# A change to a kernel

A Trainium2 kernel in Tile. Each change is traced through the code before it is run; then its result is given, and at the end why.

## The inputs

From the reference program:

~~~python
D_MODEL = 1024
BATCH = 1
SEQ = 1024
DEPTH = 2
GRID_W = 64
CTX_LEN = 256
N_MIXERS = 2
N_A = (DEPTH + N_MIXERS - 1) // N_MIXERS
N_B = DEPTH // N_MIXERS
LAST_CTX_READER = (DEPTH - 1) - ((DEPTH - 1) % N_MIXERS)
ALPHA = (2 * DEPTH) ** 0.25
BETA = (8 * DEPTH) ** -0.25
GLA_HEADS = 4
GLA_DK = D_MODEL // 2
GLA_DV = D_MODEL
GLA_DK_HEAD = GLA_DK // GLA_HEADS
GLA_DV_HEAD = GLA_DV // GLA_HEADS
GLA_RANK = 16
GLA_GATE_NORM = 16.0
GLA_CHUNK = GRID_W
GLA_Q_SCALE = GLA_DK_HEAD ** -0.5
GLA_CTX_COLS = GLA_DK + GLA_DV + 2 * GLA_RANK
GLA_IN = GLA_CTX_COLS + GLA_DK + GLA_DV
GM_WIDTH = 3 * D_MODEL
GM_GROUPS = 4
GM_CHUNK = 128
GM_ROWS_PER_CHUNK = GM_CHUNK // GRID_W
FFN_HIDDEN = -(-8 * D_MODEL // (3 * 256)) * 256
kernel_name = 'hybrid_gla_gmlp_prefix_dit'
_drawn_inputs = setup_inputs
def setup_inputs(seed: int = 0) -> dict:
    key = jax.random.key(seed)
    ks = jax.random.split(key, 24)
    D = D_MODEL
    def nrm(k, shape, s):
        return jax.random.normal(k, shape, jnp.float32) * s
    return {
        'x': nrm(ks[0], (BATCH, SEQ, D), 1.0),
        'c': nrm(ks[1], (BATCH, D), 1.0),
        'ctx': nrm(ks[2], (BATCH, CTX_LEN, D), 1.0),
        'c_ctx': nrm(ks[3], (D,), 1.0),
        'mod_w': nrm(ks[4], (DEPTH, D, 6 * D), 0.5 * D ** -0.5),
        'mod_b': nrm(ks[5], (DEPTH, 6 * D), 0.02),
        'ln_g': 1.0 + nrm(ks[6], (DEPTH, 2, D), 0.02),
        'ln_b': nrm(ks[7], (DEPTH, 2, D), 0.02),
        'gla_w_in': nrm(ks[8], (N_A, D, GLA_IN), D ** -0.5),
        'gla_w_decay': nrm(ks[9], (N_A, 2, GLA_RANK, GLA_DK), GLA_RANK ** -0.5),
        'gla_b_decay': 1.0 + nrm(ks[10], (N_A, 2, GLA_DK), 0.1),
        'gla_norm_g': 1.0 + nrm(ks[11], (N_A, GLA_DV_HEAD), 0.02),
        'gla_w_out': nrm(ks[12], (N_A, GLA_DV, D), BETA * GLA_DV ** -0.5),
        'gm_w_in': nrm(ks[13], (N_B, D, 2 * GM_WIDTH), D ** -0.5),
        'gm_ln_g': 1.0 + nrm(ks[14], (N_B, GM_WIDTH), 0.02),
        'gm_ln_b': nrm(ks[15], (N_B, GM_WIDTH), 0.02),
        'gm_w_s': nrm(ks[16], (N_B, GM_GROUPS, GM_CHUNK, GM_CHUNK), GM_CHUNK ** -0.5),
        'gm_b_s': 1.0 + nrm(ks[17], (N_B, GM_CHUNK, GM_GROUPS), 0.02),
        'gm_w_out': nrm(ks[18], (N_B, GM_WIDTH, D), BETA * GM_WIDTH ** -0.5),
        'ffn_w_gate': nrm(ks[19], (DEPTH, D, FFN_HIDDEN), D ** -0.5),
        'ffn_w_up': nrm(ks[20], (DEPTH, D, FFN_HIDDEN), D ** -0.5),
        'ffn_w_down': nrm(ks[21], (DEPTH, FFN_HIDDEN, D), BETA * FFN_HIDDEN ** -0.5),
    }
def setup_inputs(seed=0):
    import zlib
    import numpy as np
    out = dict(_drawn_inputs(seed))
    spreads = {}
    factors = {'ctx': 6.738,
     'c_ctx': 8.0,
     'mod_b': 4.215,
     'gla_w_decay': 4.64,
     'gla_b_decay': 8.0,
     'gla_norm_g': 39.487,
     'gm_ln_g': 47.88,
     'gm_ln_b': 50.073,
     'gm_b_s': 51.106}
    for name, (base, spread) in spreads.items():
        noise = np.random.default_rng([zlib.crc32(name.encode()), seed]).standard_normal(out[name].shape)
        drawn = base * np.exp(spread * noise) if base else spread * noise
        out[name] = __import__('jax').numpy.asarray(drawn.astype(out[name].dtype))
    for name, factor in factors.items():
        out[name] = (out[name] * factor).astype(out[name].dtype)
    return out
~~~

## The kernel

This version passes the check below. Parts that the changes do not touch are left out, as marked.

~~~python
import math
from contextlib import ExitStack
import concourse.bass as bass
import concourse.tile as tile
from concourse import mybir
from concourse._compat import with_exitstack
F32 = mybir.dt.float32
F32R = mybir.dt.float32r
U32 = mybir.dt.uint32
NOSYNC = mybir.DependencyInfo(mybir.DependencyClass.NoSync, mybir.DependencyReason.DATA)
AF = mybir.ActivationFunctionType
ALU = mybir.AluOpType
P = 128
D = 1024
NF = D // P
T = 1024
NT = T // P
LC = 256
NH = 4
DKH = 128
DVH = 256
RANK = 16
GATE_NORM = 16.0
CTX_COLS = 512 + 1024 + 32
HID = 2816
NHID = HID // P
GMW = 3072
NGM = GMW // P
GMG = 4
DEPTH = 2
ALPHA = (2 * DEPTH) ** 0.25
Q_SCALE = DKH ** -0.5
LN_EPS = 1e-5
RMS_EPS = 1e-6
FB = 6
NV = (3, 7)
FS = 2
FR = 10
BG = 2
EARLY = 4
# ... lines 41 to 47 stand in the diff
AHEAD = 17
LEAD = 3
LEADV = 2
# ... lines 51 to 57 stand in the diff
    tc: tile.TileContext,
    x, c, ctx_in, c_ctx, mod_w, mod_b, ln_g, ln_b,
    gla_w_in, gla_w_decay, gla_b_decay, gla_norm_g, gla_w_out,
    gm_w_in, gm_ln_g, gm_ln_b, gm_w_s, gm_b_s, gm_w_out,
    ffn_w_gate, ffn_w_up, ffn_w_down,
    cst, tri, msk,
    out,
):
    nc = tc.nc
    V = nc.vector
    S = nc.scalar
    G = nc.gpsimd
    PSUM = bass.MemoryType.PSUM
    DRAM = bass.MemoryType.DRAM
    cp = ctx.enter_context(tc.tile_pool(name="cp", bufs=1))
    rp = ctx.enter_context(tc.tile_pool(name="rp", bufs=6))
    wp = ctx.enter_context(tc.tile_pool(name="wp", bufs=6))
    zp = ctx.enter_context(tc.tile_pool(name="zp", bufs=33))
    sp = ctx.enter_context(tc.tile_pool(name="sp", bufs=8))
    kp = ctx.enter_context(tc.tile_pool(name="kp", bufs=7))
    tpool = ctx.enter_context(tc.tile_pool(name="tp", bufs=10))
    pm = ctx.enter_context(tc.tile_pool(name="pm", bufs=4, space=PSUM))
    pa = ctx.enter_context(tc.tile_pool(name="pa", bufs=4, space=PSUM))
    dr = ctx.enter_context(tc.tile_pool(name="dr", bufs=1, space=DRAM))
    cnt = [0]
    def nm(s):
        cnt[0] += 1
        return f"{s}_{cnt[0]}"
    def R(shape=(P, D), dt=F32):
        return rp.tile(list(shape), dt, tag="r", name=nm("raw"))
    def W(shape, dt=F32R):
        return wp.tile(list(shape), dt, tag="w", name=nm("w"))
    def Z(shape=(P, D), dt=F32, name="z"):
        return zp.tile(list(shape), dt, tag="z", name=nm(name))
    def SS(shape=(P, 512), dt=F32, name="s"):
        return sp.tile(list(shape), dt, tag="s", name=nm(name))
    def KK(shape=(P, P), dt=F32, name="k"):
        return kp.tile(list(shape), dt, tag="k", name=nm(name))
    def TT(n=8, name="t"):
        return tpool.tile([P, n], F32, tag="t", name=nm(name))
    def PM(shape=(P, 512)):
        return pm.tile(list(shape), F32, tag="pm", name=nm("pm"))
    def PA(shape=(P, 512)):
        return pa.tile(list(shape), F32, tag="pa", name=nm("pa"))
    def f32(ap):
        return ap.bitcast(F32)
    def sub_lo(lo, src, hi):
        V.tensor_tensor(out=lo, in0=src, in1=f32(hi), op=ALU.subtract)
    def mm3(ps, lhs, rhs, first, last):
        nc.tensor.matmul(ps, lhsT=lhs[0], rhs=rhs[0], start=first, stop=False)
        nc.tensor.matmul(ps, lhsT=lhs[0], rhs=rhs[1], start=False, stop=False)
        nc.tensor.matmul(ps, lhsT=lhs[1], rhs=rhs[0], start=False, stop=last)
    def mmf(ps, lhsT, rhs, first=True, last=True):
        nc.tensor.matmul(ps, lhsT=lhsT, rhs=rhs, start=first, stop=last)
# ... lines 112 to 126 left out
    ps = PA()
# ... lines 128 to 132 left out
    V.tensor_scalar(norm_col, norm_col, -0.5, None, op0=ALU.mult)
    def ada_acc(i, n):
        acc = Z(name="ada")
        brow = R()
        nc.sync.dma_start(brow[0:1, :], mod_b[i:i + 1, n * D:(n + 1) * D])
        for kt in range(NF):
            sc = cols0[:, 2 * kt:2 * kt + 1]
            raw = R()
            nc.sync.dma_start(raw, mod_w[i, kt * P:(kt + 1) * P, n * D:(n + 1) * D])
            if kt == 0:
                V.tensor_scalar(acc, raw, sc, None, op0=ALU.mult)
                V.tensor_tensor(out=acc[0:1, :], in0=acc[0:1, :], in1=brow[0:1, :], op=ALU.add)
            else:
                V.scalar_tensor_tensor(acc, raw, sc, acc, op0=ALU.mult, op1=ALU.add)
            if kt < NF - 1:
                yield
        return acc
    box = {}
    pending = []
    def background(steps):
        for _ in range(steps):
            if not pending:
                return
            try:
                next(pending[0])
            except StopIteration:
                pending.pop(0)
    def ada_col(acc, dst):
        ps = PA()
        for f in range(NF):
            mmf(ps[:, f:f + 1], acc[:, f * P:(f + 1) * P], ones[:, 0:1])
        V.tensor_copy(dst, ps[:, 0:NF])
    def ada_row(key, i, n):
        acc = yield from ada_acc(i, n)
        d = dr.tile([1, D], F32, name="row_" + key)
        for hh in range(2):
            sl = slice(hh * 512, (hh + 1) * 512)
            ps = PA()
            mmf(ps, ones, acc[:, sl])
            row = SS(name="grow")
            S.copy(row[0:1, :], ps[0:1, :])
            nc.sync.dma_start(d[:, sl], row[0:1, :])
        box[key] = d[0, :]
# ... lines 176 to 178 left out
    def next_cols(key, i, s, li, n_sh, n_sc):
        Sc, Bc = col_tile("S" + key), col_tile("B" + key)
# ... lines 181 to 183 left out
        V.tensor_scalar(Sc, Sc, 1.0, None, op0=ALU.add)
        t = TT(name="lb")
        o = 48 + (i * 2 + s) * 8
        V.tensor_tensor(out=t[:, 0:NF], in0=cols1[:, o:o + 8], in1=Sc, op=ALU.mult)
        V.tensor_tensor(out=Bc, in0=Bc, in1=t[:, 0:NF], op=ALU.add)
        V.scalar_tensor_tensor(Sc, Sc, -0.5, cols1[:, 32 + o:40 + o], op0=ALU.mult, op1=ALU.mult)
        box[key] = (Sc, Bc)
# ... lines 191 to 193 left out
    for n in range(2):
        rows, sums = PM(), Z((P, 2, 512), name="ada")
        for kt in range(NF):
            raw = R()
            nc.sync.dma_start(raw, mod_w[0, kt * P:(kt + 1) * P, n * D:(n + 1) * D])
            mmf(rows[0:2, :], cols0[:, 2 * kt:2 * kt + 2], raw[:, 0:512], kt == 0, kt == NF - 1)
            for cond in range(2):
                sc = cols0[:, 2 * kt + cond:2 * kt + cond + 1]
                if kt == 0:
                    V.tensor_scalar(sums[:, cond, :], raw[:, 512:1024], sc, None, op0=ALU.mult)
                else:
                    V.scalar_tensor_tensor(sums[:, cond, :], raw[:, 512:1024], sc, sums[:, cond, :],
                                           op0=ALU.mult, op1=ALU.add)
        mrow = SS(name="mrow")
        S.copy(mrow[0:2, :], rows[0:2, :])
        ps = PA((P, NF, 2))
# ... lines 210 to 213 left out
        for cond in range(2):
            V.tensor_tensor(out=(B0, S0)[n][cond], in0=ps[:, :, cond], in1=cols0[:, 18 + n * 8:26 + n * 8], op=ALU.add)
            if n == 1:
                V.tensor_scalar(S0[cond], S0[cond], 1.0, None, op0=ALU.add)
# ... lines 218 to 223 left out
    ps = PA()
    nc.tensor.transpose(ps[:, 0:112], vec1[0:112, :], ident[0:112, 0:112])
    V.tensor_copy(cols1, ps[:, 0:112])
    def new_a(half):
        return [[Z((P, 2, 512), F32R, "a") for _ in range(4)] for _ in range(2)]
    def make_a(src, Sc, Bc, dst, n):
        w = n * P
        for f in range(NF):
            ps = PA((P, w))
            for t in range(n):
                nc.tensor.transpose(ps[:, t * P:(t + 1) * P], src[t][:, f * P:(f + 1) * P], ident)
            av = SS((P, w), name="av")
            S.activation(av, ps, AF.Identity, scale=Sc[:, f:f + 1], bias=Bc[:, f:f + 1])
            hi, lo = dst(f)
            V.tensor_copy(hi, av)
            V.tensor_tensor(out=lo, in0=av, in1=f32(hi), op=ALU.subtract)
    A = [None, None]
    def a_dst(half):
        return lambda f: (A[half][0][f // 2][:, f % 2, :], A[half][1][f // 2][:, f % 2, :])
# ... lines 243 to 247 left out
    def a_dst2(tp):
        half, o = tp // 2, (tp % 2) * 256
        return lambda f: tuple(A[half][p][f // 2][:, f % 2, o:o + 256] for p in range(2))
    def load2(src, tp):
        ts = []
# ... lines 253 to 271 left out
    def w_col(w, c0):
        raw = R((P, NF, P))
        nc.sync.dma_start(raw, w[:, c0:c0 + P].rearrange("(k p) c -> p k c", p=P))
        hi, lo = W((P, NF, P)), W((P, NF, P))
# ... lines 276 to 278 left out
    def w_blk(w, c0):
        his, los = [], []
        for g in range(2):
# ... lines 282 to 284 left out
            hi, lo = W((P, 4, 256)), W((P, 4, 256))
# ... lines 286 to 290 left out
    def w_down(w, j, grow, after=None, early=False):
        raw = Z(name="wraw") if early else R()
        load = nc.sync.dma_start(raw, w[j * P:(j + 1) * P, :])
        if early:
            queue_after(load, after)
        G.tensor_tensor(out=raw, in0=raw, in1=grow, op=ALU.mult)
        hi, lo = Z(dt=F32R, name="wd"), Z(dt=F32R, name="wd") if early else W((P, D))
        queue_after(S.copy(hi, raw), after)
        sub_lo(lo, raw, hi)
        return hi, lo
    def queue_after(ins, after):
        if after is not None:
            tc.add_manual_dep(ins.ins, after.ins.name, NOSYNC, reason="slot order")
        return ins
# ... lines 305 to 331 left out
    def load_set(name, after):
        pre = S.preload_act_table_set(name)
        tc.add_manual_dep(pre.ins, after.ins.name, NOSYNC, reason="table set")
# ... lines 335 to 339 left out
    raw = R((P, NF, 32))
# ... lines 341 to 349 left out
        V.tensor_tensor(out=dst[64:96, :], in0=ps[64:96, :], in1=f32(dst[64:96, :]), op=ALU.subtract)
# ... lines 351 to 354 left out
    for half in range(2):
        ps = PM()
# ... lines 357 to 374 left out
    raw = R()
# ... lines 376 to 382 left out
    KQ = {}
    def qk_proj(c0, scale, key, half, ctile=None):
        tiles = KQ.setdefault(key, [None] * 4)
        for q in range(2):
            tiles[half * 2 + q] = Z((P, NH, 256), name=key)
        for h in range(NH):
# ... lines 389 to 391 left out
            for q in range(2):
                dst = tiles[half * 2 + q][:, h, :]
                src = ps[:, q * 256:(q + 1) * 256]
# ... lines 395 to 427 left out
    for _ in qk_proj(0, 1.0, "k", 1, kc):
        background(BG)
    ps = PM((P, LC))
    proj_col(ps, wa_v, ac_rhs)
    stack(ASC, ps, LC)
    for _ in v_proj(1, True):
        background(BG)
    def gates(d, stk, o):
        ps = PM()
# ... lines 437 to 439 left out
        after_set(S.activation(u, u, AF.Exp, scale=-1.0), expln)
        S.activation(u, u, AF.Ln, bias=1.0)
        V.scalar_tensor_tensor(u, ps, 0.0, u, op0=ALU.min, op1=ALU.subtract)
        g = Z((P, 2, 512), F32R, "g")
        S.copy(g[:, 0, :], u)
        G.tensor_tensor(out=g[:, 1, :], in0=u, in1=f32(g[:, 0, :]), op=ALU.subtract)
        return g
    def cums(ps, g, h, tmat):
        nc.tensor.matmul(ps, lhsT=g[:, 0, h * P:(h + 1) * P], rhs=tmat, start=True, stop=False)
        nc.tensor.matmul(ps, lhsT=g[:, 1, h * P:(h + 1) * P], rhs=tmat, start=False, stop=True)
# ... lines 450 to 469 left out
    def chain(steps):
        def decay(s):
            s["g"] = gates(s["d"], s["stk"], s["o"])
        def keys(s):
            tmat, s["e0"], s["dl"] = ((TFK, 2, 1), (TBK, 0, 128))[s["d"]]
            E = s["E"] = Z((P, 4, 256), name="E")
            for hp in range(2):
# ... lines 477 to 479 left out
                hs = slice(hp * 2, hp * 2 + 2)
# ... lines 481 to 491 left out
        def state(s):
            old, new, E = s["old"](), Z((P, NH, 256), name="S"), s["E"]
# ... lines 494 to 515 left out
        V.tensor_scalar(v, ss, scale, eps, op0=ALU.mult, op1=ALU.add)
# ... lines 517 to 529 left out
        V.scalar_tensor_tensor(y, w, 3.0, y, op0=ALU.subtract, op1=ALU.mult)
# ... lines 531 to 541 left out
    def stage1(n):
# ... lines 543 to 548 left out
        E = W((P, 8, P), F32)
# ... lines 550 to 555 left out
        V.tensor_tensor(out=Q[:, 1:4:2, :], in0=E[:, 1:4:2, :], in1=kh.to_broadcast([P, 2, P]), op=ALU.mult)
        V.tensor_tensor(out=Q[:, 4:6, :], in0=E[:, 4:6, :], in1=qh.to_broadcast([P, 2, P]), op=ALU.mult)
        G.tensor_tensor(out=Q[:, 6:7, :], in0=E[:, 6:7, :], in1=kh, op=ALU.mult)
# ... lines 559 to 567 left out
        V.tensor_tensor(out=X, in0=px[:, 0, :], in1=diag2, op=ALU.mult)
# ... lines 569 to 593 left out
        S.activation(junk, oh, AF.Square, accum_out=tk["ssq"][:, h:h + 1])
# ... lines 595 to 600 left out
    def row_tile(src, scale, after=None):
        row = Z(name="row")
        if scale == 1.0:
            queue_after(nc.sync.dma_start(row, src.partition_broadcast(P)), after)
            return row
        raw = R()
        nc.sync.dma_start(raw, src.partition_broadcast(P))
        queue_after(S.activation(row, raw, AF.Copy, scale=scale), after)
        return row
    def og_weights(fs, early=False):
        return [w_down(gla_w_out[0], f, box["g1t"], None, early) for f in fs]
    def og_lhs(fs, hl):
        for f in fs:
            hl.append([Z((P, T), F32R, "ogT") for _ in range(2)])
        for half in range(2):
            for f, h in zip(fs, hl):
# ... lines 617 to 619 left out
                sl = slice(half * 512, (half + 1) * 512)
# ... lines 621 to 624 left out
    def og_ops(fs):
        hl = []
        wds = box["wd0"] if fs[0] == 0 else og_weights(fs)
# ... lines 628 to 638 left out
                og["first"], og["steps"] = og_ops(OGB[0])
# ... lines 640 to 656 left out
    slots = chain(steps)
    fwd = forward()
    done, item = 0, 0
    for work in (qk_proj(CTX_COLS, Q_SCALE, "q", 1), qk_proj(0, 1.0, "k", 0), v_proj(0, False),
                 qk_proj(CTX_COLS, Q_SCALE, "q", 0)):
        for _ in work:
# ... lines 663 to 673 left out
    for _ in fwd:
        pass
    DT0, DT1, MT = PM, PA, PA
    def down_tok(t, lhs, wds):
        res = []
        for ch in range(2):
            ps = (DT0, DT1)[ch]()
            n = len(wds)
            for j in range(n):
                mm3(ps, lhs(j, t), [w[:, ch * 512:(ch + 1) * 512] for w in wds[j]], j == 0, j == n - 1)
            res.append(ps)
        return res
    def add_acc(acc, pss):
        for ch in range(2):
            sl = slice(ch * 512, (ch + 1) * 512)
            V.tensor_tensor(out=acc[:, sl], in0=acc[:, sl], in1=pss[ch], op=ALU.add)
    def stats_tok(acc):
        st = kp.tile([P, 2, 6], F32, tag="st", name=nm("st"))
        for ch in range(2):
            V.bn_stats(out=st[:, ch, :], in_=acc[:, ch * 512:(ch + 1) * 512])
        mv = TT(name="mv")
        V.bn_aggr(out=mv[:, 0:2], in_=st)
        return mv[:, 0:1], rstd(mv[:, 1:2], 1, 1.0, LN_EPS, True)
    TB, KR = {}, {}
    def new_op(name):
        TB[name] = [[Z((P, 2, 512), F32R, "t" + name.lower()) for _ in range(2)] for _ in range(2)]
    def turned(src, f):
        ps = MT()
        for t in range(4):
            nc.tensor.transpose(ps[:, t * P:(t + 1) * P], src[t][:, f * P:(f + 1) * P], ident)
        return ps
    def make_first(src, Sc, Bc):
        for g, name in enumerate(("B11", "B21")):
            new_op(name)
            KR[g] = [Z((P, 2, 512), F32, "kr") for _ in range(2)]
            for f in range(4):
                ff = g * 4 + f
                S.activation(KR[g][f // 2][:, f % 2, :], turned(src, ff), AF.Identity,
                             scale=Sc[:, ff:ff + 1], bias=Bc[:, ff:ff + 1])
                if f % 2:
                    hi, lo = [TB[name][p][f // 2] for p in range(2)]
                    S.copy(hi, KR[g][f // 2])
                    V.tensor_tensor(out=lo, in0=KR[g][f // 2], in1=f32(hi), op=ALU.subtract)
                    yield
    def make_second(src, Sc, Bc):
        for name in ("T1", "T2", "T3", "B22", "T4"):
            TB[name] = [[None] * 2 for _ in range(2)]
        for f in range(4):
            bs = []
            for g in range(2):
                ff = g * 4 + f
                bv = SS(name="bv")
                S.activation(bv, turned(src, ff), AF.Identity, scale=Sc[:, ff:ff + 1], bias=Bc[:, ff:ff + 1])
                bs.append(bv)
            k1, k2 = bs
            o1, o2 = [KR[g][f // 2][:, f % 2, :] for g in range(2)]
            t1, t2, t3 = [SS(name=n) for n in ("ta", "tb", "tc")]
            sub = ALU.subtract
            def split(name, v, e):
                for p in range(2):
                    if f % 2 == 0:
                        TB[name][p][f // 2] = Z((P, 2, 512), F32R, "t" + name.lower())
                hi, lo = [TB[name][p][f // 2][:, f % 2, :] for p in range(2)]
                S.copy(hi, v)
                e.tensor_tensor(out=lo, in0=v, in1=f32(hi), op=sub)
            V.tensor_tensor(out=t1, in0=k1, in1=o1, op=sub)
            V.tensor_tensor(out=t2, in0=k2, in1=t1, op=sub)
            split("T2", t2, V)
            split("T1", t1, V)
            V.tensor_tensor(out=t3, in0=k2, in1=k1, op=sub)
            V.tensor_tensor(out=t2, in0=o2, in1=t2, op=sub)
            split("T3", t3, G)
            split("B22", k2, G)
# ... lines 747 to 755 left out
    def w_ops(first, second, s3, split, lead):
        a11, a12 = first()
        sub, add = ALU.subtract, ALU.add
        yield split(a11)
        if lead:
            yield split(a12)
        a21, a22 = second()
        s3 = s3()
        G.tensor_tensor(out=s3, in0=a11, in1=a21, op=sub)
        V.tensor_tensor(out=a21, in0=a21, in1=a22, op=add)
        V.tensor_tensor(out=a11, in0=a21, in1=a11, op=sub)
        yield split(a11)
        yield split(a21)
        if not lead:
            yield split(a12)
        G.tensor_tensor(out=a12, in0=a12, in1=a11, op=sub)
        yield split(s3)
        yield split(a12)
        yield split(a22)
    slow = []
    def hp():
        return tc.high_priority(30)
    def step():
        if slow:
            slow[0] -= 1
            if slow[0] < 0:
                slow[0] = slow[2] - 1
                if next(slow[1], 1) == 1:
                    slow.clear()
    def run_units(units, lead):
        gens = [u[0](True) for u in units[:lead]] or [units[0][0](False)]
        rs, xss = [{} for _ in units], [{} for _ in units]
        def prod(n, p, op):
            _, product, acc_of, _ = units[n]
            xs, r = xss[n], rs[n]
            new = p[2] not in xs
            if new:
                xs[p[2]] = acc_of(p[2])
            product(xs[p[2]], op, p[1], new)
            step()
            def piece(k):
                r[k] = [SS(name=k) for _ in xs[p[2]]]
                return zip(r[k], xs[p[2]])
            with hp():
                if p is P1:
                    for d, q in piece("p1"):
                        box["p1"] = S.copy(d, q)
                elif p is P6 or p is P7:
                    for (d, q), b in zip(piece("u2" if p is P6 else "u3"), r["p1"]):
                        V.tensor_tensor(out=d, in0=b, in1=q, op=ALU.add)
                elif p is P5:
                    for d, q in piece("e"):
                        S.copy(d, q)
        ops = [next(g) for g in gens]
        yield
        if lead:
            nxt = []
            for n in range(lead):
                prod(n, P1, ops[n])
                nxt.append(next(gens[n]))
            for n in range(lead):
                prod(n, P2, nxt[n])
            ops = []
            yield
        gen = gens[0]
        for n, (_, _, _, use) in enumerate(units):
            follow = None
            if n + 1 < len(units):
                follow = gens[n + 1] if n + 1 < lead else units[n + 1][0](False)
            new = []
            prods = REST if n < lead else PROD
            while len(ops) < len(prods):
                ops.append(next(gen))
            for m, p in enumerate(prods):
                prod(n, p, ops[m])
                if follow is not None and (n + 1 >= lead or m < 5):
                    new.append(next(follow))
            ops, gen = new, follow
            use(xss[n], rs[n])
            yield
    def unit_col(w, c0, use):
        def operands(lead):
            raws = []
            def load():
                for g in range(2):
                    raw = R((P, 4, 256))
                    nc.sync.dma_start(
                        raw, w[g * 512:(g + 1) * 512, c0:c0 + 256].rearrange("(k p) c -> p k c", p=P))
                    raws.append(raw)
                return [raw[:, :, 0:P] for raw in raws]
            return w_ops(load, lambda: [raw[:, :, P:256] for raw in raws], lambda: SS((P, 4, P), name="s3"),
                         split, lead)
        def split(src):
            op = W((P, 2, 4, P))
            S.copy(op[:, 0], src)
            sub_lo(op[:, 1], src, op[:, 0])
            return op
        def product(ps, op, i, first):
            for kt in range(4):
                for n, (a, b) in enumerate(((0, 0), (0, 1), (1, 0))):
                    nc.tensor.matmul(ps[0], lhsT=op[:, a, kt, :], rhs=t_op(i, kt, b),
                                     start=first and kt == 0 and n == 0, stop=kt == 3 and n == 2,
                                     skip_group_check=True)
        return operands, product, lambda x: [(PM, PM, PA)[x]()], use
    def half(t, w):
        return t[:, w * 512:(w + 1) * 512]
    def act_blocks(func, ga, gb, xs, r):
        S.activation(half(ga, 0), xs[0][0], func)
        V.tensor_tensor(out=half(gb, 0), in0=r["p1"][0], in1=xs[1][0], op=ALU.add)
        last = G.tensor_tensor(out=half(gb, 1), in0=r["u3"][0], in1=r["e"][0], op=ALU.add)
        V.tensor_tensor(out=half(ga, 1), in0=r["u2"][0], in1=xs[2][0], op=ALU.add)
        S.activation(half(ga, 1), half(ga, 1), func)
        S.activation(gb, gb, func)
        return last
    def mul_blocks(ga, gb, xs, r):
        def mul(e, dst, in1):
            e.tensor_tensor(out=dst, in0=dst, in1=in1, op=ALU.mult)
        mul(V, half(ga, 0), xs[0][0])
        for k, x, g, w in (("p1", 1, gb, 0), ("u2", 2, ga, 1)):
            t = r[k][0]
            V.tensor_tensor(out=t, in0=t, in1=xs[x][0], op=ALU.add)
            mul(V, half(g, w), t)
# ... lines 878 to 886 stand in the diff
            mean, y = stats_tok(a)
            if t in NV:
                V.tensor_scalar(a, a, mean, y, op0=ALU.subtract, op1=ALU.mult)
                return
            my = TT(name="my")[:, 0:1]
            V.scalar_tensor_tensor(my, mean, -1.0, y, op0=ALU.mult, op1=ALU.mult)
            S.activation(a, a, AF.Identity, scale=y, bias=my)
        def finish(half):
            ts = range(half * 4, half * 4 + 4)
            yield from (make_first, make_second)[half]([acc[t] for t in ts], *box[key])
            for t in ts:
                nc.sync.dma_start(xn_d[t * P:(t + 1) * P, :], acc[t])
        return norm, finish
    def finish_out(after):
        grow, brow = row_tile(ln_g[1, 1], -0.5, after), row_tile(ln_b[1, 1], 1.0, after)
        def norm(a, t):
            mean, y = stats_tok(a)
            cuts = 2 if t == NT - 1 else 1
            for n in range(cuts):
                w = D // cuts
                sl = slice(n * w, (n + 1) * w)
                V.scalar_tensor_tensor(a[:, sl], a[:, sl], mean, grow[:, sl], op0=ALU.subtract, op1=ALU.mult)
                V.scalar_tensor_tensor(a[:, sl], a[:, sl], y, brow[:, sl], op0=ALU.mult, op1=ALU.add)
                nc.sync.dma_start(out[0, t * P:(t + 1) * P, sl], a[:, sl])
        return norm, lambda half: iter(())
    def last_block(run, js, finish, units):
        run(js, range(4), True)
        first = finish(0)
        for n, t in enumerate(range(4, NT)):
            next(first, None)
            if n == 0:
                next(units, None)
            run(js, [t], True)
        for _ in first:
            pass
        second = finish(1)
        slow.extend([DELAY, second, GAP])
        next(units, None)
        slow.clear()
        for _ in second:
            pass
        for _ in units:
            pass
    def residual(i, s, xn_d):
        def start(after):
            grow = row_tile(ln_g[i, s], -0.5 * ALPHA, after)
            for t in range(NT):
                acc[t] = Z(name="acc")
                queue_after(nc.sync.dma_start(acc[t], xn_d[t * P:(t + 1) * P, :]), after)
                V.tensor_tensor(out=acc[t], in0=acc[t], in1=grow, op=ALU.mult)
# ... lines 937 to 988 stand in the diff
        lhs, wds, first = ops
        for t in ts:
            pss = down_tok(t, lhs, wds)
            if first:
                xt = R()
                nc.sync.dma_start(xt, x[0, t * P:(t + 1) * P, :])
                acc[t] = Z(name="acc")
                for ch in range(2):
                    sl = slice(ch * 512, (ch + 1) * 512)
                    V.scalar_tensor_tensor(acc[t][:, sl], xt[:, sl], ALPHA, pss[ch], op0=ALU.mult, op1=ALU.add)
            else:
                add_acc(acc[t], pss)
            if last:
                norm(acc[t], t)
    def ffn_units(i, h_d, steps):
        tiles = {}
        def gate(u):
            def use(xs, r):
                tiles[u] = [Z(name="gate"), Z(name="gate")]
                box["last"] = act_blocks(AF.Silu, *tiles[u], xs, r)
            return unit_col(ffn_w_gate[i], u * 256, use)
# ... lines 1010 to 1024 stand in the diff
        pass
    op = og["first"]
    for fs in OGB[1:]:
        nxt, steps = og_ops(fs)
        for t in range(NT):
            og_run(op, [t])
            for _ in range(2 * (t + 1) * len(fs) // NT - 2 * t * len(fs) // NT):
                next(steps)
        op = nxt
    pending += later[EARLY:]
    last_block(og_run, op, finish, ffn_units(0, h0_d, FBG))
# ... lines 1036 to 1042 stand in the diff
        def load(g, o):
            raw = R((P, 4, 256))
            nc.sync.dma_start(raw, w[g * 512:(g + 1) * 512, c0 + o:c0 + o + 256].rearrange("(k p) c -> p k c", p=P))
            return raw
        def operands(lead):
            return w_ops(lambda: [load(0, 0), load(1, 0)], lambda: [load(0, 256), load(1, 256)],
                         lambda: Z((P, 4, 256), name="s3"), split, lead)
        def split(src):
            hi, lo = W((P, 4, 256)), W((P, 4, 256))
            S.copy(hi, src)
            sub_lo(lo, src, hi)
            return hi, lo
        def product(ps, op, i, first):
            for h in range(2):
                for q in range(2):
                    o, t = ps[h][:, q * 256:(q + 1) * 256], h * 2 + q
                    for kt in range(4):
                        for n, (a, b) in enumerate(((0, 0), (0, 1), (1, 0))):
                            nc.tensor.matmul(o, lhsT=t_op(i, kt, b)[:, t * P:(t + 1) * P], rhs=op[a][:, kt, :],
                                             start=first and q == 0 and kt == 0 and n == 0, stop=kt == 3 and n == 2,
                                             skip_group_check=True)
        def use(xs, r):
            for n in range(2):
                for w_ in range(2):
                    vt = Z((P, 2, 2, 256), name="gv")
                    q3 = lambda t: t.rearrange("p (s c) -> p s c", s=2)
                    if w_ == 0:
                        S.activation(vt[:, :, 0, :], q3(xs[0][n]), AF.Gelu)
                        V.tensor_tensor(out=vt[:, :, 1, :], in0=q3(r["p1"][n]), in1=q3(xs[1][n]), op=ALU.add)
                        S.activation(vt[:, :, 1, :], vt[:, :, 1, :], AF.Gelu)
                    else:
                        V.tensor_tensor(out=vt[:, :, 0, :], in0=q3(r["u2"][n]), in1=q3(xs[2][n]), op=ALU.add)
                        G.tensor_tensor(out=vt[:, :, 1, :], in0=q3(r["u3"][n]), in1=q3(r["e"][n]), op=ALU.add)
# ... lines 1076 to 1079 left out
                    nc.sync.dma_start(
                        gv_d[t0 * P:(t0 + 2) * P, c0 - GMW:c0 - GMW + 512].rearrange("(q p) c -> p q c", p=P),
# ... lines 1082 to 1085 left out
        x1 = PA if vb == 0 else PM
        return operands, product, lambda x: [(PM, x1, PA)[x]() for _ in range(2)], use
    mv = cp.tile([P, NT, 2], F32, name="gmv")
    gr = cp.tile([P, 2, NT], F32, name="grs")
    bs_col = cp.tile([P, GMG], F32, name="bs_col")
    nc.sync.dma_start(bs_col, gm_b_s[0])
    per_g = NGM // GMG
    gm, vhs = {}, {}
    def v_stats():
        for t in range(NT):
            V.bn_aggr(out=mv[:, t, :], in_=gst[:, t])
        V.tensor_scalar(gr[:, 0, :], rstd(mv[:, :, 1], NT, 1.0, LN_EPS, True), -0.5, None, op0=ALU.mult)
        V.scalar_tensor_tensor(gr[:, 1, :], mv[:, :, 0], -1.0, gr[:, 0, :], op0=ALU.mult, op1=ALU.mult)
    def spatial_load(g):
        raw = gm[g] = KK(name="gw")
        nc.sync.dma_start(raw, gm_w_s[0, g])
    def spatial_turn(g):
        ps = PA((P, P))
# ... lines 1104 to 1106 left out
        V.tensor_scalar(dg, ident, bs_col[:, g:g + 1], None, op0=ALU.mult)
        gm[g] = [wT, dg]
    def spatial_rows(g):
        wT, dg = gm[g]
        ps = PA((P, 2, P))
        mmf(ps[:, 0, :], ones, wT)
        mmf(ps[:, 1, :], ones, dg)
        rows = [KK(name="rows") for _ in range(2)]
        for q in range(2):
            V.tensor_copy(rows[q], ps[:, q, :])
        gm[g] = [wT] + rows
    def v_load(ct):
        vh = vhs[ct] = Z((P, NT, P))
        nc.sync.dma_start(vh, gv_d[:, ct * P:(ct + 1) * P].rearrange("(t p) c -> p t c", p=P))
    def v_norm(ct):
        vh = vhs[ct]
        for t in range(NT):
            S.activation(vh[:, t, :], vh[:, t, :], AF.Identity, scale=gr[:, 0, t:t + 1], bias=gr[:, 1, t:t + 1])
    def ready(u, g):
        if g is not None:
            spatial_turn(g)
        v_norm(2 * u)
        yield
        if g is not None:
# ... lines 1131 to 1139 stand in the diff
        bias = KK(name="bias")
        V.scalar_tensor_tensor(bias, rs, cols1[:, 24 + ct:25 + ct], rb,
                               op0=ALU.mult, op1=ALU.add)
        for half in range(2):
            pv = PA((P, 4, P))
            for q in range(4):
                mmf(pv[:, q, :], vh[:, half * 4 + q, :], wT)
            s = SS((P, 4, P), name="sv")
            V.scalar_tensor_tensor(s, pv, cols1[:, ct:ct + 1],
                                   bias.unsqueeze(1).to_broadcast([P, 4, P]), op0=ALU.mult, op1=ALU.add)
            sl = slice(half * 512, (half + 1) * 512)
            G.tensor_tensor(out=gu[:, sl], in0=gu[:, sl], in1=s.rearrange("p a c -> p (a c)"), op=ALU.mult)
    def v_next(u):
        if u == GMW // 256:
            return
        g = 2 * u // per_g if u == 0 else (2 * u + 2) // per_g
        g = g if g not in gm and g < GMG else None
        v_load(2 * u)
        v_load(2 * u + 1)
        if g is not None:
            spatial_load(g)
        slow.extend([VDEL, ready(u, g), 2])
    def unit_u(u):
        def use(xs, r):
            ga, gb = Z(name="gu"), Z(name="gu")
# ... lines 1165 to 1178 stand in the diff
        'gla_b_decay', 'gla_norm_g', 'gla_w_out', 'gm_w_in', 'gm_ln_g', 'gm_ln_b', 'gm_w_s', 'gm_b_s',
        'gm_w_out', 'ffn_w_gate', 'ffn_w_up', 'ffn_w_down']
_OUTS = [((1, T, D), 'float32')]
def _consts():
    import numpy as np
    i = np.arange(P)
    eye = np.eye(P, dtype=np.float32)
    cst = np.concatenate([eye, 1.0 + eye, np.ones((P, P), np.float32)], 1).astype(np.float32)
    j, k = i[:, None], i[None, :]
    m = P // 2
    def f(a):
        return a.astype(np.float32) / np.float32(GATE_NORM)
    t1f, t4f = f(j <= k), f(j > k)
    t2f = t1f - f(j <= m - 1)
    t1b, t4b = f(j >= k), f(j < k)
    t2b = t1b - f(j >= m)
    tri = np.concatenate([t2f, -t2f, t1f, t4f, t4b, t1b, t2b, -t2b], 1).astype(np.float32)
    msk = (j > k).astype(np.uint32)
    return {"cst": cst, "tri": tri, "msk": msk}
def kernel(**inputs):
# ... lines 1199 to 1207 left out
    for name, a in given.items():
        a = _np.ascontiguousarray(a)
        arrays[f"in_{name}_dram"] = a
        args.append(nc.dram_tensor(f"in_{name}_dram", a.shape, _mybir.dt.from_np(a.dtype), kind="ExternalInput").ap())
    for i, (shape, dtype) in enumerate(_OUTS):
        dt = _mybir.dt.from_np(_np.dtype(dtype))
        args.append(nc.dram_tensor(f"out_{i}_dram", shape, dt, kind="ExternalOutput").ap())
# ... lines 1215 to 1218 left out
~~~

## The check

Each version is built for the chip and then run in the instruction-level simulator with its race detector on. The run must end, and the outputs must be finite and agree with the reference within bounds. A version can fail by a data race, a semaphore race, a deadlock, NaN or inf, wrong values, a read of memory that it has not written, or a refusal by the build. The simulator fills memory that was never written with NaN and refuses most reads of bytes that still belong to an earlier tile. Tile gives a tile its slot at its first write; tiles of one tag take their slots in the order in which the code first writes them, while other ready work may be reordered; a deadlock over slots is found when the kernel is built. The race detector takes semaphore waits and drains, with what follows from them, as order. Queue order serves between TensorE's matmuls and transposes, except in the row-tile case below; on another engine it does not order a compute instruction's write after an earlier compute instruction's read, whatever the distance. It also counts as data races, when nothing orders them, two engines on one PSUM bank and 32-partition quadrant, reads included; two matmuls from different row tiles of one tiling mode into one bank and quadrant; and two Pool instructions in which different Q7 cores both read or both write the same 16 partitions, the cores being counted from each operand's start partition. A wait on an engine's compute instruction covers its earlier compute instructions. Most reads of SBUF or PSUM bytes last written under another tensor's name are refused, padding included.

## Change 1, to the kernel above

~~~diff
--- before.py
+++ after.py
@@ -41,7 +41,6 @@
 BGR = 2
 FBG = 2
 VDEL = 2
-OPEN = 1
 LATE = 2
 LATES = (2, 0)
 LEADF = 2
@@ -51,7 +50,8 @@
 GAP = 1
 DELAY = 2
 OGB = [[0, 1], [2, 3], [4, 5, 6, 7]]
-SIZES = {"g2": [3] * 5 + [2, 5], "g3": [3] * 5 + [2, 2, 5], "g4": [3] * 5 + [2, 5]}
+TAIL = 3
+AHD = 2
 @with_exitstack
 def backbone(
     ctx: ExitStack,
@@ -878,9 +878,19 @@
         t = r["u3"][0]
         G.tensor_tensor(out=t, in0=t, in1=r["e"][0], op=ALU.add)
         mul(G, half(gb, 1), t)
-    def store_rows(dst, c0, ga, gb):
-        nc.sync.dma_start(dst[c0:c0 + P, :], ga)
-        nc.sync.dma_start(dst[c0 + P:c0 + 2 * P, :], gb)
+    def store_hidden(dst, u, ga, gb):
+        (a11, a21), (a12, a22) = [[half(t, w) for w in range(2)] for t in (ga, gb)]
+        s3, z = SS(name="hs3"), Z(name="hs")
+        s2, s4 = half(z, 0), half(z, 1)
+        rows = dst[u * P:(u + 1) * P]
+        nc.sync.dma_start(rows[:, 2:4].rearrange("p a c -> p (a c)"), gb)
+        G.tensor_tensor(out=s3, in0=a11, in1=a21, op=ALU.subtract)
+        nc.sync.dma_start(rows[:, 6], s3)
+        G.tensor_tensor(out=a21, in0=a21, in1=a22, op=ALU.add)
+        nc.sync.dma_start(rows[:, 0:2].rearrange("p a c -> p (a c)"), ga)
+        V.tensor_tensor(out=s2, in0=a21, in1=a11, op=ALU.subtract)
+        V.tensor_tensor(out=s4, in0=a12, in1=s2, op=ALU.subtract)
+        nc.sync.dma_start(rows[:, 4:6].rearrange("p a c -> p (a c)"), z)
     acc = [None] * NT
     def finish_next(i, s, key, xn_d, after):
         def norm(a, t):
@@ -937,52 +947,163 @@
             brow = row_tile(ln_b[i, s], ALPHA, after)
             return lambda t: G.tensor_tensor(out=acc[t], in0=acc[t], in1=brow, op=ALU.add)
         return start
-    def out_product(n, hidden, w_out, gate, fin, after, start, units):
-        grow, wds = box.pop("opened", None) or (row_tile(box[gate], 1.0, after), {})
-        hT = {}
-        def prep(js):
-            for j in js:
-                if j not in wds:
-                    wds[j] = w_down(w_out, j, grow, after=after)
-                hT[j] = hidden(j, after, js is blocks[-1])
-        def run(js, ts, last=False):
-            def lhs(jj, t):
-                r = hT[js[jj]]
-                if len(r) == 2:
-                    return [r[p][:, t * P:(t + 1) * P] for p in range(2)]
-                return [r[2][t // 4][:, p, t % 4 * P:(t % 4 + 1) * P] for p in range(2)]
-            for t in ts:
-                add_acc(acc[t], down_tok(t, lhs, [wds[j] for j in js]))
-                if last:
-                    norm(acc[t], t)
-        sizes = SIZES[gate]
-        blocks = [list(range(sum(sizes[:b]), sum(sizes[:b + 1]))) for b in range(len(sizes))]
-        prep(blocks[0])
+    def out_product(n, h_d, w_out, gate, fin, after, start, units):
+        sub, add, mul = ALU.subtract, ALU.add, ALU.mult
+        nd = (n + 1) // 2
+        raw, box2 = {}, {}
+        def pairs(d):
+            return min(2, n - 2 * d)
+        def w_load(k, c, d):
+            m = pairs(d)
+            t = raw[k, c, d] = Z((P, 2, 512), name="wq")
+            src = w_out[d * 512:d * 512 + m * 256, c * 512:(c + 1) * 512]
+            queue_after(nc.sync.dma_start(t[:, 0:m], src.rearrange("(s h p) c -> h p s c", h=2, p=P)[k]), after)
+        def get(k, c, d):
+            return raw[k, c, d][:, 0:pairs(d)]
+        def comb(e, k, c, a, b, op, d):
+            e.tensor_tensor(out=get(k, c, d), in0=get(*a, d), in1=get(*b, d), op=op)
+        def right(p, d):
+            if p == 1:
+                w_load(0, 0, d)
+                return get(0, 0, d)
+            if p == 2:
+                w_load(1, 0, d)
+                return get(1, 0, d)
+            if p == 5:
+                w_load(0, 1, d)
+                comb(G, 0, 0, (0, 1), (0, 0), sub, d)
+                return get(0, 0, d)
+            if p == 6:
+                w_load(1, 1, d)
+                comb(G, 0, 0, (1, 1), (0, 0), sub, d)
+                return get(0, 0, d)
+            if p == 3:
+                return get(1, 1, d)
+            if p == 7:
+                return get(0, 1, d)
+            return get(1, 0, d)
+        def behind(p, d):
+            if p == 6:
+                comb(G, 1, 0, (1, 0), (0, 0), sub, d)
+            if p == 3:
+                comb(G, 0, 1, (1, 1), (0, 1), sub, d)
+        LEFT = {1: 0, 2: 2, 5: 1, 6: 4, 3: 5, 7: 6, 4: 3}
+        def prep(p, d):
+            m = pairs(d)
+            tail = p == 4 and d >= nd - TAIL
+            lo_a = R((P, 2, 512), F32R)
+            av = lo_a[:, 0:m]
+            src = h_d[d * 256:d * 256 + m * P, LEFT[p]].rearrange("(s p) c -> p s c", p=P)
+            nc.sync.dma_start(f32(av), src)
+            hi_a = (Z if tail else W)((P, 2, 512), F32R)
+            S.copy(hi_a[:, 0:m], f32(av))
+            V.tensor_tensor(out=av, in0=f32(av), in1=f32(hi_a[:, 0:m]), op=sub)
+            bv = right(p, d)
+            hi_b, lo_b = W((P, 2, 512), F32R), (Z if tail else W)((P, 2, 512), F32R)
+            S.copy(hi_b[:, 0:m], bv)
+            sub_lo(lo_b[:, 0:m], bv, hi_b[:, 0:m])
+            behind(p, d)
+            return (hi_a, lo_a), (hi_b, lo_b)
+        todo = [(p, d) for p in (1, 2, 5, 6, 3, 7, 4) for d in range(nd)]
+        ops = []
+        def operands(k):
+            while len(ops) <= min(k + AHD, len(todo) - 1):
+                ops.append(prep(*todo[len(ops)]))
+            return ops[k]
+        def tile_mm(ps, op, d, t, first):
+            (ha, la), (hb, lb) = op
+            m = pairs(d)
+            for s in range(m):
+                c = slice(t * P, (t + 1) * P)
+                for i, (a, b) in enumerate(((ha, hb), (ha, lb), (la, hb))):
+                    nc.tensor.matmul(ps, lhsT=a[:, s, c], rhs=b[:, s, :], start=first and s == 0 and i == 0,
+                                     stop=s == m - 1 and i == 2, skip_group_check=True)
+        banks = {}
+        def product(p, x, among=None, done=None, tail=0):
+            new = x not in banks
+            if new:
+                banks[x] = [(PM, PM, PA)[x]() for _ in range(4)]
+            k0 = todo.index((p, 0))
+            for d in range(nd - tail):
+                op = operands(k0 + d)
+                for t in range(4):
+                    tile_mm(banks[x][t], op, d, t, new and d == 0)
+                    if d == nd - 1:
+                        done(t, banks[x][t])
+                if among is not None:
+                    next(among, None)
+            if tail:
+                last = [operands(k0 + d) for d in range(nd - tail, nd)]
+                next(units, None)
+                for t in range(4):
+                    for d, op in zip(range(nd - tail, nd), last):
+                        tile_mm(banks[x][t], op, d, t, False)
+                    done(t, banks[x][t])
+        grow = row_tile(box[gate], 1.0, after)
+        g1, g2 = half(grow, 0), half(grow, 1)
+        pz = [Z((P, 2, 512), name="p1") for _ in range(2)]
+        p1 = [pz[t // 2][:, t % 2, :] for t in range(4)]
+        w, u2 = {}, {}
+        def add_to(e, t, c, v):
+            a = half(acc[t], c)
+            e.tensor_tensor(out=a, in0=a, in1=v, op=add)
+        def tt(e, o, a, b, op):
+            e.tensor_tensor(out=o, in0=a, in1=b, op=op)
+        def done1(t, ps):
+            queue_after(S.copy(p1[t], ps), after)
+        def done2(t, ps):
+            c = SS(name="c11")
+            tt(V, c, ps, g1, mul)
+            add_to(G, t, 0, c)
+        def done5(t, ps):
+            w[t] = SS(name="w")
+            tt(V, w[t], p1[t], ps, add)
+        def done6(t, ps):
+            if t % 2 == 0:
+                u2[t] = Z((P, 2, 512), name="u2")
+                u2[t + 1] = u2[t][:, 1, :]
+                u2[t] = u2[t][:, 0, :]
+            tt(V, u2[t], p1[t], ps, add)
+        def done3(t, ps):
+            tt(V, u2[t], u2[t], ps, add)
+            tt(V, u2[t], u2[t], g2, mul)
+            add_to(V, t, 1, u2[t])
+            norm(acc[t], t)
+            c = SS(name="c21")
+            tt(G, c, p1[t], g1, mul)
+            add_to(G, 4 + t, 0, c)
+        def done7(t, ps):
+            tt(V, w[t], w[t], ps, add)
+            tt(G, w[t], w[t], g2, mul)
+            add_to(G, 4 + t, 1, w[t])
+        def done4(t, ps):
+            c = SS(name="c21")
+            tt(V, c, ps, g1, mul)
+            add_to(V, 4 + t, 0, c)
+            norm(acc[4 + t], 4 + t)
+        product(1, 0, done=done1)
         offset = start(after)
         norm, finish = fin(after)
-        for b in range(len(blocks) - 1):
-            prep(blocks[b + 1])
-            run(blocks[b], range(NT))
-            if b < 2:
-                for t in range(b * 4, b * 4 + 4):
-                    offset(t)
-        last_block(run, blocks[-1], finish, units)
-    def loaded(src):
-        def hidden(j, after, apart):
-            raw = R()
-            nc.sync.dma_start(raw, src[j * P:(j + 1) * P, :])
-            if apart:
-                hs = [Z((P, 2, 512), F32R, "hT") for _ in range(2)]
-                for h in range(2):
-                    sl = raw[:, h * 512:(h + 1) * 512]
-                    queue_after(S.copy(hs[h][:, 0], sl), after)
-                    sub_lo(hs[h][:, 1], sl, hs[h][:, 0])
-                return None, None, hs
-            hi, lo = [Z((P, T), F32R, "hT") for _ in range(2)]
-            queue_after(S.copy(hi, raw), after)
-            sub_lo(lo, raw, hi)
-            return hi, lo
-        return hidden
+        product(2, 0, done=done2)
+        banks.pop(0)
+        for t in range(NT):
+            offset(t)
+        product(5, 2, done=done5)
+        product(6, 1, done=done6)
+        product(3, 2, done=done3)
+        first = finish(0)
+        product(7, 1, first, done7)
+        for _ in first:
+            pass
+        product(4, 1, None, done4, TAIL)
+        second = finish(1)
+        slow.extend([DELAY, second, GAP])
+        next(units, None)
+        slow.clear()
+        for _ in second:
+            pass
+        for _ in units:
+            pass
     xn1 = dr.tile([T, D], F32, name="xn1")
     norm, finish = finish_next(0, 0, "SB1", xn1, box["F"])
     def og_run(ops, ts, last=False):
@@ -1010,15 +1131,15 @@
         def up(u):
             def use(xs, r):
                 mul_blocks(*tiles[u], xs, r)
-                store_rows(h_d, u * 256, *tiles[u])
+                store_hidden(h_d, u, *tiles[u])
                 background(steps)
             return unit_col(ffn_w_up[i], u * 256, use)
         return run_units([k(u) for u in range(HID // 256) for k in (gate, up)], LEAD)
     def ffn_down(i, h_d, key, ln, xn_d, fin, units):
-        out_product(NHID, loaded(h_d), ffn_w_down[i], key, fin, box["last"],
+        out_product(NHID // 2, h_d, ffn_w_down[i], key, fin, box["p1"],
                     residual(*ln, xn_d), units)
-    h0_d = dr.tile([HID, T], F32, name="h0_d")
-    h1_d = dr.tile([HID, T], F32, name="h1_d")
+    h0_d = dr.tile([HID // 2, 7, 512], F32, name="h0_d")
+    h1_d = dr.tile([HID // 2, 7, 512], F32, name="h1_d")
     xn2 = dr.tile([T, D], F32, name="xn2")
     xn3 = dr.tile([T, D], F32, name="xn3")
     for _ in og["steps"]:
@@ -1036,7 +1157,7 @@
     background(99)
     gw_in = gm_w_in[0]
     gv_d = dr.tile([T, GMW], F32, name="gv_d")
-    gu_d = dr.tile([GMW, T], F32, name="gu_d")
+    gu_d = dr.tile([GMW // 2, 7, 512], F32, name="gu_d")
     NVB = GMW // 512
     gst = cp.tile([P, NT, NVB, 6], F32, name="gst")
     def unit_tok(w, c0, vb):
@@ -1131,9 +1252,6 @@
             spatial_rows(g)
         v_norm(2 * u + 1)
         yield
-        if u == GMW // 256 - 1:
-            grow = row_tile(box["g3"], 1.0)
-            box["opened"] = grow, {j: w_down(gm_w_out[0], j, grow) for j in range(OPEN)}
     def v_mix(ct, gu):
         wT, rs, rb = gm[ct // per_g]
         vh = vhs.pop(ct)
@@ -1165,14 +1283,14 @@
             box["last"] = act_blocks(AF.Gelu, ga, gb, xs, r)
             v_mix(2 * u, ga)
             v_mix(2 * u + 1, gb)
-            store_rows(gu_d, u * 256, ga, gb)
+            store_hidden(gu_d, u, ga, gb)
             v_next(u + 1)
         return unit_col(gw_in, u * 256, use)
     def gm_units():
         return run_units([unit_tok(gw_in, GMW + vb * 512, vb) for vb in range(NVB)]
                          + [unit_u(u) for u in range(GMW // 256)], LEADV)
     ffn_down(0, h0_d, "g2", (0, 0), xn1, lambda after: finish_next(0, 1, "SB2", xn2, after), gm_units())
-    out_product(NGM, loaded(gu_d), gm_w_out[0], "g3", lambda after: finish_next(1, 0, "SB3", xn3, after),
+    out_product(NGM // 2, gu_d, gm_w_out[0], "g3", lambda after: finish_next(1, 0, "SB3", xn3, after),
                 box["p1"], residual(0, 1, xn2), ffn_units(1, h1_d, 0))
     ffn_down(1, h1_d, "g4", (1, 0), xn3, finish_out, iter(()))
 _INS = ['x', 'c', 'ctx', 'c_ctx', 'mod_w', 'mod_b', 'ln_g', 'ln_b', 'gla_w_in', 'gla_w_decay',
~~~

### Trace

1. Hunks in order.
 - Constants: `OPEN` and `SIZES` go; `TAIL = 3` and `AHD = 2` come.
 - `store_rows` becomes `store_hidden`: one SS tile, one Z tile and four stores to `[rows, 7, 512]`.
 - `out_product` is rewritten as a seven-product form. It touches tags r, w, z, s and all PM and PA banks. `loaded` goes.
 - `up` calls `store_hidden`. `ffn_down` passes `NHID // 2` and `box["p1"]`. `h0_d` and `h1_d` become `[1408, 7, 512]`.
 - `gu_d` becomes `[1536, 7, 512]`.
 - `ready` loses the `opened` block. `unit_u` and the g3 call change to match.

2. `store_hidden`. With `ga` = (a11, a21) and `gb` = (a12, a22), planes 2:4 take a12 and a22, plane 6 takes a11-a21, then a21 becomes S1 = a21+a22. Planes 0:2 take a11 and S1, and planes 4:6 take S2 = S1-a11 and S4 = a12-S2. Rows are u*128..u*128+127: the last FFN unit, u=10, ends at 1408, and the last gMLP unit, u=11, ends at 1536. Both fill their tensors exactly. Does the in-place `out=a21` overtake the read for `s3`? Both are tracked accesses of `ga`, so Tile records a write-after-read between them, and the `ga` store is a tracked read after the write. Every operand is SBUF, as GpSimd requires; the Trainium skill's PSUM page bars it from PSUM.

3. Left operands. `LEFT` maps 1→0 (A11), 2→2 (A12), 5→1 (S1), 6→4 (S2), 3→5 (S4), 7→6 (S3), 4→3 (A22). Rows `d*256 + s*128 + p` are unit u=2d+s. For n=11, nd=6 and pairs(5)=1, so d=5 reads rows 1280..1407. For n=12 every d has two.

4. Right operands. `"(s h p) c -> h p s c"` with `[k]` takes weight rows d*512+s*256+k*128+p, the hidden rows of unit 2d+s, half k: B11, B21, B12 and B22 for (0,0), (1,0), (0,1) and (1,1). P5 makes raw00 = B12-B11 = T1. P6 makes raw00 = B22-T1 = T2, then `behind` makes raw10 = B21-T2 = -T4. P3 uses B22, then raw01 = B22-B12 = T3. P7 uses T3 and P4 uses -T4. Each in-place step comes after that plane's earlier split, where it has one; raw01 has none before P3 overwrites it. At d=5 with m=1 the second half of each tile stays unwritten, but `get`, `hi_a[:, 0:m]` and `for s in range(m)` stay inside 0:1, so no NaN is read.

5. Sums. Bank set 0 holds P1, copied by `done1`, then P1+P2 = C11. Set 2 holds P5 and `w` = P1+P5; after P3 it holds P5+P3. Set 1 holds P6 and `u2` = P1+P6. `done3`: u2+P5+P3 = C12. Set 1 becomes P6+P7, and `done7` gives P1+P5+P6+P7 = C22. Set 1 then gains -P4, and `done4` with the earlier `p1*g1` gives C21 = P1+P6+P7-P4. All four match Winograd's form. g1 and g2 scale the correct column halves. `norm(acc[t])` follows both halves for t=0..3 in `done3` and for 4..7 in `done4`.

6. Does reading `ps` between P1 and P2 break accumulation? `start` is true only for a new set at d=0, s=0, i=0, and each t owns a 2 KiB bank, so no other group clears its bits. The Trainium skill's PSUM page says later flagless matmuls add where bits are set, that last_mm has no observable effect, and that a synchronised mid-group read is allowed. VectorE takes only one PSUM input in each `tt`.

7. PSUM slots. Set 0 takes four PM, set 2 four PA, and set 1 four PM after `done2` has read set 0. `make_first` needs PA through `turned`, and is first stepped in product 7, after `done3` has finished with set 2. `next(units)` inside the tail runs only to the first `yield` of `run_units`, before any `acc_of`, so no unit wants PM while set 1 is open. This closes without a cycle.

8. W and R. A normal operation takes three W and one R; with `AHD = 2`, the third operation's first W write waits for the first operation's matmuls, which do not read anything later. At the P1 to P2 boundary, operation 7 is prepared before `done1` in code; it waits on operation 5's matmuls, and those do not wait on `done1`. In the tail, three `hi_b` W and three `lo_a` R are held. FFN units then ask for six R and three W; gMLP units for four R and four W. The excess waits only for tail matmuls, whose operands were all first written earlier (tail `hi_a` and `lo_b` are Z). No cycle.

9. Z, 33 slots, in the tightest call, the final one with two `finish_out` rows held. Gate row 1, raw00+raw10+raw01 18, `pz` 2, acc 8 and finish rows 2 make 31. The residual rows are gone by the offsets. In P6, raw11[0] and raw11[1] make 33; raw11[2] waits for raw00[0], freed by `behind(6, 0)`, which needs only W slots returned by P5 matmuls. After P6's preparation raw00 is gone: 31 again, and the two `u2` tiles make 33 exactly. It fits.

10. Z for the middle calls. After P3: raw10 6, raw01 6, acc 8 and gate row 1 make 21. Before the first `make_first` step, P7 has prepared d=0..2, leaving 18; twelve tiles arrive three per step while raw01 empties. The six tail tiles come in P4 preparation. Before them, the fifth step reaches the stores of acc[0..3], and raw10 is also emptying. `make_second` meets the same live set as before, with `pz`, `u2` and tail tiles freed by work not depending on it; lines 747 to 755 are left out.

11. Z and SS in units. TB may hold 28. The FFN adds one background accumulator, `ga`, `gb` and z, giving 32; the next gate pair can wait for stores. A gMLP unit has 28+2+1+2 = 33 with the next `vh` pair, and the next `ga`/`gb` wait for stores that wait for nothing later. SS: p1, u2, u3, e, the next s3 and `hs3` are six of eight. In the product four `w` tiles stay from P5 to P7, leaving four for the short-lived `c`.

12. Is `lo_a` legal as float32r? The load goes through `f32(av)`, so the sync-queue DMA does not cast, and the matmul reads bytes last written by VectorE with an F32R output. The name is unchanged across the bitcast. A builder check that examines every earlier writer is not printed; this remains a small doubt.

13. Names and waits. `norm` is bound by `fin(after)` before product 3 calls it; `half` is the function by then. The removed `opened` pop and its only writer go together. `box["p1"]` exists once the preceding units are exhausted. DRAM reads of `h_d` follow tracked writes of the same tile.

14. Weighing: algebra, bounds and PSUM order agree, and the slot counts peak at the limit without a circular wait. The riskiest new access is the `u2` write taking Z slot 33 in the last call, closed by `behind(6, d)` having released every raw00. Remaining doubts are the in-place float32r operand and unseen slot users. The forecast is a pass.

Verdict before the run: it passes the check (chance of passing: 74 in 100).

### Result

The version passed the check. It also gave the right result on a Trainium2 chip.

## Why change 1 passed

A near version deadlocked:

~~~text
DeadlockException: Deadlock detected!
Tile pm_2023_11406 (needed by I-11408, InstMatmult from kernel.py::1182) is waiting for a slot of tag 'pm' of pool 'pm' (bufs=4); all of that tag's slots are held by pm_1843_10388, pm_1844_10389, pm_1845_10390, pm_1846_10391.
Tile raw_1988_11230 (needed by I-11231, InstDMACopy from kernel.py::997) is waiting for a slot of tag 'r' of pool 'rp' (bufs=6); all of that tag's slots are held by raw_1972_11148, raw_1973_11150, raw_1976_11156, raw_1977_11158, raw_1980_11164, raw_1984_11197.
[cut]
~~~

From that version to this one:

~~~diff
--- before.py
+++ after.py
@@ -1035,4 +1035,5 @@
             if tail:
                 last = [operands(k0 + d) for d in range(nd - tail, nd)]
+                next(units, None)
                 for t in range(4):
                     for d, op in zip(range(nd - tail, nd), last):
@@ -1095,5 +1096,4 @@
         for _ in first:
             pass
-        next(units, None)
         product(4, 1, None, done4, TAIL)
         second = finish(1)
~~~

The riskiest place is where the next units start while set 1 still holds all four PM banks until `done4`. Their W tiles are freed only by unit products, their R tiles only by later unit operands that need those W slots, and the first product needs PM. In this version `last = [operands(k0 + d) for d in range(nd - tail, nd)]` comes before `next(units, None)`. All three tail operands thus get slots first: three `lo_a` in R, three `hi_b` in W, the rest in Z. The units' excess tiles wait only for tail matmuls, which then lack nothing.

In the near version the units started before `product(4, ...)`. The numbering fits the gMLP units: raw_1972, 1973, 1976 and 1977 are their four R (two loads, then two W names, for each of the two lead units), and raw_1980 and 1984 the `lo_a` of d=2 and d=3. raw_1988, for d=4, waits. Even once d=2 is released, four plus three tail `lo_a` is seven R against six. W likely fails too: four unit tiles plus three for d=2 exceed six; the printed message does not show that tag. Counted from the hunk headers, line 1182 is the matmul in `unit_tok`, so pm_2023 is for a gMLP unit product; it waits on pm_1843 to pm_1846, set 1. The rule, that slots go in the code's write order, comes from the stated check; the two waits come from the message, and the code joins them into a cycle.

The trace in hindsight. Step 8 decided it: it counted three `hi_b` and three `lo_a` against the units' requests and saw that only the excess waits for the tail. Step 7 supplied the other half, that the units reach only the first `yield` before asking for PM. Step 14 named the `u2` write as riskiest instead; its count of 33 in step 9 recounts correctly. Step 10 leaned on left-out lines and step 12 left the builder's float32r check open. The pass settles that this build accepts the in-place `lo_a` and that the slots suffice; the correct chip result was a separate run.

To carry over. When a next phase's first tiles are requested inside a product that still holds the accumulator banks that phase needs, check that all operands needed to finish that product are first written before them, and count each shared tag in that order.
